# A change to a kernel

A Trainium2 kernel in raw Bass. Each change is traced through the code before it is run; then its result is given, and at the end why.

## The inputs

From the reference program:

~~~python
D_MODEL = 1024
BATCH = 1
SEQ = 1024
DEPTH = 2
DEC_BATCH = 8
DEC_SEQ = 16
PAST_LEN = 1024
CHUNK = 64
N_A = DEPTH // 2
N_B = DEPTH - N_A
HGRN_EXPAND = 128
A_WIDTH = D_MODEL
A_HEADS = A_WIDTH // HGRN_EXPAND
A_DK = HGRN_EXPAND
A_DV = A_WIDTH // A_HEADS
B_HEADS = 16
Q_LORA = 512
KV_LORA = 256
NOPE_DIM = 128
ROPE_DIM = 64
B_DV = 128
B_WIDTH = B_HEADS * B_DV
Q_BLOCK = 128
ROPE_BASE = 10000.0
EPS = 1e-6
NEG_INF = -1e30
ATTN_SCALE = (NOPE_DIM + ROPE_DIM) ** -0.5
ALPHA = (2 * DEPTH) ** 0.25
BETA = (8 * DEPTH) ** -0.25
kernel_name = 'hybrid_hgrn2_mla_yoco_stream_step'
_drawn_inputs = setup_inputs
def setup_inputs(seed: int = 0) -> dict:
    key = jax.random.key(seed)
    ks = jax.random.split(key, 20)
    nrm = lambda k, shp, s: jax.random.normal(k, shp, jnp.float32) * s
    return {
        'x_prompt': nrm(ks[0], (BATCH, SEQ, D_MODEL), 1.0),
        'x_sample': nrm(ks[1], (DEC_BATCH, DEC_SEQ, D_MODEL), 1.0),
        'state_hgrn': nrm(ks[2], (N_A, DEC_BATCH, A_HEADS, A_DK, A_DV), 0.5),
        'cache_ckv': nrm(ks[3], (DEC_BATCH, PAST_LEN, KV_LORA), 1.0),
        'cache_krope': nrm(ks[4], (DEC_BATCH, PAST_LEN, ROPE_DIM), 1.0),
        'w_in_a': nrm(ks[5], (N_A, D_MODEL, 4 * A_WIDTH), D_MODEL ** -0.5),
        'lb_gamma': nrm(ks[6], (N_A + 1, A_WIDTH), 0.1),
        'a_norm_g': 1.0 + nrm(ks[7], (N_A, A_DV), 0.02),
        'w_out_a': nrm(ks[8], (N_A, A_WIDTH, D_MODEL), BETA * A_WIDTH ** -0.5),
        'w_dkv': nrm(ks[9], (D_MODEL, KV_LORA + ROPE_DIM), D_MODEL ** -0.5),
        'kv_norm_g': 1.0 + nrm(ks[10], (KV_LORA,), 0.02),
        'w_uk': nrm(ks[11], (KV_LORA, B_HEADS, NOPE_DIM), KV_LORA ** -0.5),
        'w_uv': nrm(ks[12], (KV_LORA, B_HEADS, B_DV), KV_LORA ** -0.5),
        'w_in_b': nrm(ks[13], (N_B, D_MODEL, Q_LORA + B_WIDTH), D_MODEL ** -0.5),
        'q_norm_g': 1.0 + nrm(ks[14], (N_B, Q_LORA), 0.02),
        'w_uq': nrm(ks[15], (N_B, Q_LORA, B_HEADS * (NOPE_DIM + ROPE_DIM)), Q_LORA ** -0.5),
        'w_out_b': nrm(ks[16], (N_B, B_WIDTH, D_MODEL), BETA * B_WIDTH ** -0.5),
        'ln_g': 1.0 + nrm(ks[17], (DEPTH, D_MODEL), 0.02),
        'ln_b': nrm(ks[18], (DEPTH, D_MODEL), 0.02),
    }
def setup_inputs(seed=0):
    import zlib
    import numpy as np
    out = dict(_drawn_inputs(seed))
    spreads = {}
    factors = {'cache_ckv': 5.324,
     'cache_krope': 8.0,
     'a_norm_g': 8.0,
     'kv_norm_g': 2.73,
     'w_uk': 3.165,
     'q_norm_g': 8.0,
     'w_uq': 2.881}
    for name, (base, spread) in spreads.items():
        noise = np.random.default_rng([zlib.crc32(name.encode()), seed]).standard_normal(out[name].shape)
        drawn = base * np.exp(spread * noise) if base else spread * noise
        out[name] = jnp.asarray(drawn.astype(out[name].dtype))
    for name, factor in factors.items():
        out[name] = (out[name] * factor).astype(out[name].dtype)
    return out
~~~

## The kernel

This version passes the check below. Parts that the changes do not touch are left out, as marked.

~~~python
from contextlib import ExitStack
import numpy as np
import concourse.bass as bass
from concourse import mybir
F32 = mybir.dt.float32
F32R = mybir.dt.float32r
I32 = mybir.dt.int32
ACT = mybir.ActivationFunctionType
ALU = mybir.AluOpType
AX = mybir.AxisListType
P = 128
D = 1024
# ... lines 13 to 146 left out
def phase_mixer_a(nc, k, x_all):
# ... lines 148 to 150 left out
    with ExitStack() as ctx:
        m = Core(nc, ctx)
        sh = k.shared
        first = Arena(nc, (sh.base, sh.base + 6 * KD * P * 4))
# ... lines 155 to 336 left out
        def _(pe):
# ... lines 338 to 341 left out
            def step(i, h):
# ... lines 343 to 346 left out
                elif not (isinstance(h, int) and h == 1):
# ... lines 348 to 355 left out
                elif s in ("K0", "K1"):
# ... lines 357 to 359 left out
                elif s in ("C0", "C1"):
# ... lines 361 to 370 left out
                elif s in ("S0", "S1"):
# ... lines 372 to 376 left out
                elif s in ("O0", "O1"):
# ... lines 378 to 386 left out
                elif s in ("OT0", "OT1", "SOT"):
# ... lines 388 to 391 left out
                elif s == "SI":
# ... lines 393 to 395 left out
                elif s == "SO":
# ... lines 397 to 423 left out
            def body(h, proj, gla):
# ... lines 425 to 439 left out
                for c in range(4):
# ... lines 441 to 448 left out
                    elif gla:
# ... lines 450 to 626 left out
        def _(dve):
# ... lines 628 to 663 left out
            def body(h, proj, gla):
# ... lines 665 to 704 left out
                def gated(s, n):
                    dve.wait_ge(pe_did[s], h)
                    w = 4 * P if n < 2 else P
                    cols = slice(4 * P * n, 4 * P * n + w)
                    nc.vector.scalar_tensor_tensor(out=sg[:, cols], in0=bank(s)[:, 0:w], scalar=ang[:, 0:1], in1=sg[:, cols], op0=ALU.mult, op1=ALU.mult).then_inc(out_of[s], 1)
# ... lines 710 to 743 left out
                if gla:
# ... lines 745 to 750 left out
                    gated("OT0", 0)
# ... lines 752 to 767 left out
                if gla:
# ... lines 769 to 774 left out
                    gated("OT1", 1)
# ... lines 776 to 780 left out
                    gated("SOT", 2)
# ... lines 782 to 827 left out
def middle_programs(nc, k, m, kept_at, heads):
# ... lines 829 to 885 left out
    bank = k.bank
# ... lines 887 to 1014 left out
    def _(pe):
        def turn_tile(t):
# ... lines 1017 to 1019 left out
            elif t == 2:
                pe.wait_ge(sum_done, 4)
            elif t > 2:
# ... lines 1023 to 1027 left out
        for t in range(3, NT):
# ... lines 1029 to 1036 left out
            elif t == 7:
# ... lines 1038 to 1323 left out
    def bank_free(pe, b):
        if b < 3:
            pe.wait_ge(gate_out, HEADS - 1)
        elif b < 6:
            pe.wait_ge(gate_out, HEADS)
        elif b == 6:
# ... lines 1330 to 1334 left out
    block.S = dict(wh_ready=wh_ready, wl_ready=wl_ready, first_high=first_high, first_low=first_low, gh_ready=gh_ready, gl_ready=gl_ready,
                   y_done=y_done, sum_done=sum_done, stats_done=stats_done, mv_done=mv_done, rstd_step=rstd_step,
                   x_ready=x_ready, gain_done=gain_done)
# ... lines 1338 to 1341 left out
ORDER = [(0, 0), (0, 2), (0, 1), (0, 3), (1, 0), (1, 2), (1, 1), (1, 3)]
NG = len(ORDER)
UNITS = 2 * NG
def unit(u):
    return u // 4 * 2 + u % 2, u // 2 % 2
def place_of(u):
    G, half = unit(u)
    e, g = ORDER[G]
# ... lines 1350 to 1375 left out
def heads_programs(nc, k, m, kept_at):
# ... lines 1377 to 1405 left out
    bank = k.bank
    names = ("uq_loaded ukv_loaded wh_ready wl_ready table_loaded proj_done proj_high proj_out rope_cos rope_moved rope_sin rope_sum rq_high rq_out s_done masked max_done "
             "exp_done inv_done scale_go p_ready t_done t_high t_out pv_done o_out ql_stored qr_stored qs_ready").split()
    S = {n: m.sem("h_" + n) for n in names}
# ... lines 1410 to 1412 left out
    def gate_of(g, last):
        return last_gates[:, g % 2] if last and g >= NG - 2 else gate[:, g % 2]
# ... lines 1415 to 1427 left out
    def value_out(G):
        return bank[:, 7, G % 2 * GQ:G % 2 * GQ + GQ]
# ... lines 1430 to 1459 left out
    def _(sp):
# ... lines 1461 to 1467 left out
        def load_last_gates():
            for g in (NG - 2, NG - 1):
                e, qg = ORDER[g]
                sp.dma_start(last_gates[:, g % 2], rows("scratch_gate", PAIRS - 1, e)[:, GQ * qg:GQ * qg + GQ]).then_inc(last_gates_loaded, 16)
        def body(pr, first, last):
# ... lines 1473 to 1476 left out
            for g in range(NG):
                sp.wait_ge(S["o_out"], pr * 8 + g + 1)
                e, qg = ORDER[g]
                sp.dma_start(rows("scratch_og", pr, e)[:, GQ * qg:GQ * qg + GQ], gate_of(g, last)).then_inc(og_stored[g % 2], 16)
                if g + 2 < (NG - 2 if last else NG):
# ... lines 1482 to 1511 left out
    def _(pe):
        def W(v, a, c):
            return v(w_h)[:, a, c], v(w_l)[:, a, c]
        def proj(pr, s, first):
            i, b = step_of(s, first), place(s, first)
            earlier = [j for j in range(i) if place((FIRST_PROJ if first else PROJ)[j], first) == b]
            if s == ("R0" if first else "QA0"):
                pe.wait_ge(S["wl_ready"], pr * WPARTS + 4)
            if s == "KA0":
                pe.wait_ge(S["wl_ready"], pr * WPARTS + WPARTS)
            if earlier:
                pe.wait_ge(S["proj_out"], pr * NP + earlier[-1] + 1)
            elif first:
                k.bank_free(pe, b)
            elif b == 1:
                pe.wait_ge(S["proj_out"], pr * NP)
            elif b < 4:
                pe.wait_ge(S["exp_done"], pr * UNITS - 1 + b // 2)
            else:
                pe.wait_ge(S["t_out"], pr * len(TSTEPS))
            if s == "QL":
                pe.wait_ge(S["qs_ready"], pr * 2 + 2)
                for j in range(4):
                    e, a = j // 2, j % 2
                    mm = nc.tensor.matmul(bank[:, b, j * P:j * P + P], ukt[:, e, a * P:a * P + P], qs[:, e], start=True, stop=True)
            elif s[0] in "QR":
                tg = int(s[-1])
                cols = slice(tg * TG, tg * TG + TG)
                for a in range(4):
                    if s[0] == "R":
                        left = W(uq, a, slice(2 * NOPE, 2 * QD))
                    else:
                        o = NOPE * (s[1] == "B")
                        left = W(uq, a, slice(o, o + NOPE))
                    mm = product(nc, bank[:, b, 0:TG], left, (k.cq_h[:, a, cols], k.cq_l[:, a, cols]), a == 0, a == 3)
            elif s == "UT":
                for j in range(4):
                    e, a = j // 2, j % 2
                    mm = nc.tensor.transpose(bank[:, b, j * P:j * P + P], uk(w_raw)[:, a, e * P:e * P + P], k.ident[:])
            elif s[0] == "K":
                o, cols = P * (s[1] == "B"), slice(BANK * int(s[2]), BANK * int(s[2]) + BANK)
                for a in range(2):
                    mm = product(nc, bank[:, b], W(uk, a, slice(o, o + P)), (k.ct_h[:, a, cols], k.ct_l[:, a, cols]), a == 0, a == 1)
            else:
                for j in range(2):
                    cols = slice((2 * int(s[1]) + j) * P, (2 * int(s[1]) + j) * P + P)
                    for a in range(2):
                        mm = product(nc, bank[:, b, j * GQ:j * GQ + GQ], (k.ct_h[:, a, cols], k.ct_l[:, a, cols]), W(uv, a, slice(0, GQ)), a == 0, a == 1)
            mm.then_inc(S["proj_done"], 1)
        def scores(pr, u, first=False):
            e, qb, g = place_of(u)
            if u < 2:
                pe.wait_ge(S["proj_out"], pr * NP + (STEP["R1"] if u == 0 else step_of("V0", first)) + 1)
            else:
                pe.wait_ge(S["exp_done"], pr * UNITS + u - 1)
            if u in (0, 1, 5):
                pe.wait_ge(S["rq_out"], pr * 3 + (1, 2, 3)[min(u, 2)])
            if u in (8, 9, 13):
                pe.wait_ge(S["proj_out"], pr * NP + STEP[{8: "QB0", 9: "QB1", 13: "QB2"}[u]] + 1)
            q = slice(qb * P, qb * P + P)
            n = P * (qb + 1)
            w = n if n <= BANK else n // 2
            for c in range(n // w):
                out, kc = bank[:, 2 * (u % 2) + c, 0:w], slice(c * w, c * w + w)
                product(nc, out, (qn_h[:, e, q], qn_l[:, e, q]), (kt_h[:, e, kc], kt_l[:, e, kc]), True, False)
                nc.tensor.matmul(out, rq[:, e, q], k.kr_l[:, kc], start=False, stop=False)
                mm = nc.tensor.matmul(out, rq[:, e, q], k.kr_h[:, kc], start=False, stop=True)
            mm.then_inc(S["s_done"], 1)
        def turn(pr, u):
            e, qb, g = place_of(u)
            pe.wait_ge(S["p_ready"], pr * UNITS + u + 1)
            for i, (uu, place, w) in enumerate(TSTEPS):
                if uu != u:
                    continue
                if i >= TB:
                    pe.wait_ge(S["t_out"], pr * len(TSTEPS) + i - TB + 1)
                else:
                    pe.wait_ge(S["proj_out"], pr * NP + STEP[("V1", "V2", "V3")[i]] + 1)
                for j in range(w):
                    key = 2 * g + 1 - (place + j)
                    mm = nc.tensor.transpose(bank[:, 4 + i % TB, j * P:j * P + P], p[:, u % PB, key * P:(key + 1) * P], k.ident[:])
                mm.then_inc(S["t_done"], 1)
        def values(pr, G, first):
            e, g = ORDER[G]
            pe.wait_ge(S["t_out"], pr * len(TSTEPS) + last_turn(G // 2 * 4 + 2 + G % 2))
            if G == 0:
                pe.wait_ge(S["proj_out"], pr * NP + STEP["V3"] + 1)
            if G == 0 and first:
                k.bank_free(pe, 7)
            else:
                pe.wait_ge(S["o_out"], pr * NG + G)
            nb = 2 * (g + 1)
            order = [*range(1, nb), 0]
            for i in order:
                b, cols = nb - 1 - i, slice(e * P, e * P + P)
                q = slice(0 if i else P, GQ)
                mm = product(nc, value_out(G)[:, q], (v_h[:, b, cols], v_l[:, b, cols]),
                             (pt_h[G % 2][:, i, q], pt_l[G % 2][:, i, q]), i == 1, i == order[-1])
            mm.then_inc(S["pv_done"], 1)
        for s in FIRST_PROJ[:7]:
            proj(0, s, True)
        def body(pr, first, last):
            for s in ("UT", "V0", "R2") if first else ("UT", "V0"):
                proj(pr, s, first)
            scores(pr, 0)
            proj(pr, "V1", first)
            scores(pr, 1, first)
            for s in ("V2", "V3"):
                proj(pr, s, first)
            scores(pr, 2)
            for u in range(UNITS):
                if u in BESIDE and not (last and BESIDE[u][1]):
                    s, n = BESIDE[u]
                    proj(pr + n, s, first and not n)
                if last and KEYS_FROM <= u < KEYS_FROM + NKT - 1:
                    k.samples.turn_first(pe, u - KEYS_FROM)
                if u + 3 < UNITS:
                    scores(pr, u + 3)
                if u >= 4 and u % 4 < 2:
                    values(pr, u // 4 * 2 - 2 + u % 2, first)
                turn(pr, u)
            values(pr, NG - 2, first)
            if not last:
                proj(pr + 1, "R2", False)
            else:
                k.samples.turn_first(pe, NKT - 1)
            values(pr, NG - 1, first)
        pairs(pe, body)
    def split_high(act, pr, i):
        if i == 0:
            act.wait_ge(S["uq_loaded"], pr * 64 + 64)
            if not (isinstance(pr, int) and pr == 0):
                act.wait_ge(S["proj_done"], pr * NP - 1)
        if i == 4:
            act.wait_ge(S["ukv_loaded"], pr * 32 + 32)
        round_high(nc, piece(w_h, i), piece(w_raw, i)).then_inc(S["wh_ready"], 1)
    @block.scalar
    def _(act):
        def proj(pr, s, first):
            i, b = step_of(s, first), bank[:, place(s, first)]
            if s[0] == "R":
                tg = int(s[1])
                act.wait_ge(S["rope_sum"], pr * 3 + tg + 1)
                if first and tg == 0:
                    k.gates_stored(act)
                if tg == 2:
                    if not first:
                        act.wait_ge(S["qr_stored"], pr * 16)
                    nc.scalar.copy(qr[0:RD], rope_sums(tg)[:, :, SEQ - 2 * TG:TG])
                nc.scalar.activation(rq[0:RD, :, tg * TG:tg * TG + TG], rope_sums(tg), ACT.Identity, scale=SCALE).then_inc(S["rq_high"], 1)
                return
            act.wait_ge(S["proj_done"], pr * NP + i + 1)
            if s == "UT":
                nc.scalar.copy(flat(ukt[:]), b).then_inc(S["proj_high"], 1)
            elif s == "QL":
                if not first:
                    act.wait_ge(S["ql_stored"], pr * 16)
                nc.scalar.copy(flat(qlat[:]), b).then_inc(S["proj_high"], 1)
            elif s[0] == "Q":
                e, tg = "AB".index(s[1]), int(s[2])
                if tg == 2:
                    nc.scalar.copy(qs[:, e], b[:, SEQ - 2 * TG:TG]).then_inc(S["qs_ready"], 1)
                nc.scalar.activation(qn_h[:, e, tg * TG:tg * TG + TG], b[:, 0:TG], ACT.Identity, scale=SCALE).then_inc(S["proj_high"], 1)
            elif s[0] == "K":
                e, c = "AB".index(s[1]), int(s[2])
                round_high(nc, kt_h[:, e, c * BANK:(c + 1) * BANK], b).then_inc(S["proj_high"], 1)
            else:
                c = int(s[1])
                round_high(nc, flat(v_h[:, 2 * c:2 * c + 2]), b).then_inc(S["proj_high"], 1)
        def shift(pr, tg, first):
            act.wait_ge(S["rope_cos"], pr * 3 + tg + 1)
            x = bank[:, place(f"R{tg}", first), 0:TG]
            for a, b in ((0, 32), (32, 0), (64, 96), (96, 64)):
                last = nc.scalar.copy(rope_part(tg, 1)[b:b + 32], x[a:a + 32])
# ... lines 1686 to 1693 left out
        def turned(pr, u):
            for i, (uu, place, w) in enumerate(TSTEPS):
# ... lines 1696 to 1698 left out
                G, half = unit(u)
                if half == 0 and G >= 2 and place == 1:
                    act.wait_ge(S["pv_done"], pr * NG + G - 1)
                q = slice(half * P, half * P + P)
                round_high(nc, pt_h[G % 2][:, place:place + w, q], bank[:, 4 + i % TB, 0:w * P].rearrange("p (a q) -> p a q", a=w)).then_inc(S["t_high"], 1)
# ... lines 1704 to 1756 left out
    def _(dve):
# ... lines 1758 to 1778 left out
        def proj(pr, s, first):
            i, b = STEP[s], bank[:, place(s, first)]
            dve.wait_ge(S["proj_high"], pr * HIGHS + HIGH_COUNT[s])
            if s in ("UT", "QL"):
                dve.sem_inc(S["proj_out"], 1)
            elif s[0] == "Q":
                e, tg = "AB".index(s[1]), int(s[2])
                at = (slice(None), e, slice(tg * TG, tg * TG + TG))
                scaled_low(qn_l[at], b[:, 0:TG], qn_h[at]).then_inc(S["proj_out"], 1)
            elif s[0] == "K":
                e, c = "AB".index(s[1]), int(s[2])
                at = (slice(None), e, slice(c * BANK, (c + 1) * BANK))
                round_low(nc, kt_l[at], b, kt_h[at]).then_inc(S["proj_out"], 1)
            else:
                c = int(s[1])
                round_low(nc, flat(v_l[:, 2 * c:2 * c + 2]), b, flat(v_h[:, 2 * c:2 * c + 2])).then_inc(S["proj_out"], 1)
        def largest(pr, u):
            dve.wait_ge(S["s_done"], pr * UNITS + u + 1)
            n = P * (place_of(u)[1] + 1)
            b, end = (0, n) if n <= BANK else (1, n // 2)
            nc.vector.memset(bank[0:CH, 2 * (u % 2) + b, end - CH:end], MASKED).then_inc(S["masked"], 1)
            dve.wait_ge(S["masked"], pr * UNITS + u + 1)
            if u >= PB:
                dve.wait_ge(S["exp_done"], pr * UNITS + u - PB + 1)
            nc.vector.tensor_reduce(mx[:, u % PB], scores_of(u), AX.X if n <= BANK else AX.XY, ALU.max, negate=True).then_inc(S["max_done"], 1)
        def inverted(pr, u):
            dve.wait_ge(S["exp_done"], pr * UNITS + u + 1)
            nc.vector.reciprocal(rsum[:, u % PB], rsum[:, u % PB]).then_inc(S["inv_done"], 1)
        def turned(pr, u):
            for i, (uu, place, w) in enumerate(TSTEPS):
                if uu != u:
                    continue
                dve.wait_ge(S["t_high"], pr * len(TSTEPS) + i + 1)
                G, half = unit(u)
                at = (slice(None), slice(place, place + w), slice(half * P, half * P + P))
                round_low(nc, pt_l[G % 2][at], bank[:, 4 + i % TB, 0:w * P].rearrange("p (a q) -> p a q", a=w), pt_h[G % 2][at]).then_inc(S["t_out"], 1)
        def gated(pr, G, last):
            x = gate_of(G, last)
            dve.wait_ge(S["pv_done"], pr * NG + G + 1)
            if last and G >= NG - 2:
                dve.wait_ge(last_gates_loaded, 32)
            else:
                dve.wait_ge(gate_loaded[G % 2], pr * 64 + 16 * (G // 2) + 16)
            nc.vector.tensor_tensor(x, value_out(G), x, ALU.mult).then_inc(S["o_out"], 1)
        dve.wait_ge(S["table_loaded"], 32)
        cosines(0, 0, True)
        cosines(0, 1, True)
        sines(0, 0)
        sines(0, 1)
        proj(0, "QA0", True)
        rope_low(0, 0)
        proj(0, "QA1", True)
        rope_low(0, 1)
        for s in ("KA0", "KA1", "QA2"):
            proj(0, s, True)
        def body(pr, first, last):
            if first:
                dve.wait_ge(S["proj_out"], step_of("UT", first))
            for s in ("UT", "V0"):
                proj(pr, s, first)
            if first:
                cosines(pr, 2, first)
            largest(pr, 0)
            proj(pr, "V1", first)
            largest(pr, 1)
            if first:
                sines(pr, 2)
            proj(pr, "V2", first)
            inverted(pr, 0)
            proj(pr, "V3", first)
            rope_low(pr, 2)
            inverted(pr, 1)
            largest(pr, 2)
            for u in range(UNITS):
                if u % 2 == 0 and 0 < u and u + 2 < UNITS:
                    inverted(pr, u + 2)
                if u in BESIDE and not (last and BESIDE[u][1]):
                    s, n = BESIDE[u]
                    if s[0] == "R":
                        cosines(pr + 1, int(s[1]), False)
                    else:
                        proj(pr + n, s, first and not n)
                if last and KEYS_FROM <= u < KEYS_FROM + NKT - 1:
                    k.samples.first_keys_low(dve, u - KEYS_FROM)
                if (u % 2 or u == 0) and u + 2 < UNITS:
                    inverted(pr, u + 2)
                if u + 3 < UNITS:
                    largest(pr, u + 3)
                if u >= 4 and u % 4 < 2:
                    gated(pr, u // 4 * 2 - 2 + u % 2, last)
                if u in SPLITS and not last:
                    for i in SPLITS[u]:
                        split_low(dve, pr + 1, i)
                if u == UNITS - 1 and not last:
                    sines(pr + 1, 0)
                    gated(pr, NG - 2, last)
                turned(pr, u)
                if u == UNITS - 1 and last:
                    gated(pr, NG - 2, last)
            if not last:
                sines(pr + 1, 1)
                cosines(pr + 1, 2, False)
                rope_low(pr + 1, 0)
                rope_low(pr + 1, 1)
                gated(pr, NG - 1, last)
                sines(pr + 1, 2)
            else:
                k.samples.first_queries_low(dve)
                k.samples.first_keys_low(dve, NKT - 1)
                for n in range(NCP - 1):
                    k.samples.cache_low(dve, 0, 0, n)
                gated(pr, NG - 1, last)
        pairs(dve, body)
    def bank_free(pe, b):
        if b == 1:
            pe.wait_ge(S["proj_out"], PAIRS * NP)
        elif b < 4:
            pe.wait_ge(S["exp_done"], PAIRS * UNITS - 1 + b // 2)
        elif b < 7:
            pe.wait_ge(S["t_out"], PAIRS * len(TSTEPS))
        else:
            pe.wait_ge(S["o_out"], PAIRS * NG)
    block.bank_free = bank_free
    block.S, block.og_stored = S, og_stored
    block.split_high = lambda act, i: split_high(act, 0, i)
    block.split_low = lambda dve, i: split_low(dve, 0, i)
    return block
KB = PAST // P
KS = PAST + SLEN
KC = 352
KPAD = 3 * KC
QS = HEADS * SLEN
TURNS = ["W1", "W4", "W2", "W3", "K0", "K1", "K2", "K3", "K4", "K5", "K6", "W0"]
BEFORE = TURNS[:4]
NCP = 3
def samples_programs(nc, k, m, kept_at, heads):
    d = k.d
    block = Programs()
    kr_at = kept_at + 4 * (KEPT - 2 * SEQ)
    tables_end = heads.tables_at + 8 * T
    ends = nc.sbuf_top + 2 * KD * T * 4
    early = Arena(nc, (kept_at, kr_at))
    late = Arena(nc, (tables_end, ends), (kr_at, heads.weights_at))
    beside = Arena(nc, (heads.tables_at - 8 * T, heads.tables_at))
    spare = Arena(nc, (heads.weights_at, heads.stage_at - 2 * GQ * 4))
    ct_h, ct_l, kt_h, kt_l = [None] * 2, [None] * 2, [None] * 2, [None] * 2
    block.first_rows_at = kept_at
    ct_h[0], ct_l[0] = early.take("s_ct_h0", [2, KPAD], F32R), early.take("s_ct_l0", [2, KPAD], F32R)
    kt_h[0], kt_l[0] = early.take("s_kt_h0", [KPAD], F32R), early.take("s_kt_l0", [KPAD], F32R)
    q_h, q_l = early.take("s_q_h", [2, 2, QS], F32R), early.take("s_q_l", [2, 2, QS], F32R)
    kr_raw = early.take("s_kr_raw", [2, KB + 1, 2, RD])
    c_raw1 = early.take("s_c_raw1", [KB + 1, KVL])
    ql_raw = spare.take("s_ql_raw", [HEADS, 2, P])
    rq = spare.take("s_rq", [2, QS], F32R)
    qr_raw = Arena(nc, (heads.tables_at, tables_end)).take("s_qr_raw", [HEADS, P])
    c_raw = [k.stage[:, 0:(KB + 1) * KVL].rearrange("p (j e) -> p j e", e=KVL), c_raw1[:]]
    c_h, c_l = late.take("s_c_h", [2, KB + 1, KVL], F32R), late.take("s_c_l", [2, KB + 1, KVL], F32R)
    block.middle_at = late.regions[0][0]
    ct_h[1], ct_l[1] = late.take("s_ct_h1", [2, KPAD], F32R), late.take("s_ct_l1", [2, KPAD], F32R)
    kt_h[1], kt_l[1] = late.take("s_kt_h1", [KPAD], F32R), late.take("s_kt_l1", [KPAD], F32R)
    block.middle_end = late.regions[0][0]
    pt_h, pt_l = late.take("s_pt_h", [KB + 1, QS], F32R), late.take("s_pt_l", [KB + 1, QS], F32R)
    p = beside.take("s_p", [2, KPAD])
    olat = late.take("s_olat", [2, HEADS, P])
    gate = Arena(nc, (heads.tables_at, tables_end)).take("s_gate", [HEADS, P])
    mx = late.take("s_mx", [2, 1])
    rsum = late.take("s_rsum", [2, 1])
    bank = k.bank
    uv = flat(ql_raw[:].rearrange("p h a t -> p h (a t)")).rearrange("p (a e) -> p a e", a=2)
    names = ("q_loaded uv_loaded zeroed qh_ready ql_ready s_done masked max_done exp_done inv_done p_ready t_done t_high t_out "
             "o_done o_out ch_ready cl_ready uv_done uv_out og_stored").split()
    S = {n: m.sem("s_" + n) for n in names}
# ... lines 1951 to 2022 left out
    def _(pool):
        pool.wait_ge(heads.S["pv_done"], PAIRS * NG)
        pool.wait_ge(heads.S["o_out"], PAIRS * NG)
# ... lines 2026 to 2055 left out
    def _(pe):
# ... lines 2057 to 2080 left out
        def scores(i, par, qt, beside):
            q = slice(qt * P, qt * P + P)
            for n, c in enumerate((1, 2, 0) if qt == 0 else (0, 1, 2)):
                if qt == 0 and c == 0 and not (isinstance(i, int) and i < 2):
                    pe.wait_ge(S["o_out"], i - 1)
# ... lines 2086 to 2138 left out
        pe.wait_ge(S["o_out"], NSEQ - 1)
        values(NSEQ - 1, 1, None)
    def project_values(pe, j):
        if j == 0:
            pe.wait_ge(S["uv_loaded"], 32)
            pe.wait_ge(S["o_out"], NSEQ)
# ... lines 2145 to 2188 left out
    def _(act):
# ... lines 2190 to 2207 left out
        def exp(i, qt):
# ... lines 2209 to 2211 left out
            elif qt == 1 and not (isinstance(i, int) and i == 0):
# ... lines 2213 to 2218 left out
        def result(i):
# ... lines 2220 to 2222 left out
            o.then_inc(S["o_out"], 1)
# ... lines 2224 to 2385 left out
    block.S = S
    block.spare_at, block.late_at, block.kr_at = heads.weights_at, tables_end, kr_at
    return block
def output_programs(nc, k, m, kept_at, middle, heads, samples):
# ... lines 2390 to 2398 left out
    first = Arena(nc, (kept_at, samples.kr_at), (heads.stage_at, heads.stage_at + 4 * STAGE))
# ... lines 2400 to 2404 left out
        both = nc.alloc_sbuf_tensor_at(name, [P, 2] + shape, F32R, offset=at)
# ... lines 2406 to 2420 left out
    bank = k.bank
# ... lines 2422 to 2441 left out
    def _(sp):
# ... lines 2443 to 2456 left out
        sp.wait_ge(samples.S["o_out"], NSEQ)
# ... lines 2458 to 2502 left out
    def _(pe):
        def columns(t, kt):
# ... lines 2505 to 2508 left out
            elif t == 0 and kt % GP == GP - 1:
                mm.then_inc(part_done, 1)
        for kt in range(nk):
            pe.wait_ge(first_low, kt // GP + 1)
            pe.wait_ge(wl_ready, kt + 1)
            for t in range(first_tiles):
                if kt == 0 and t < first_tiles - 1:
                    continue
                if kt == 0:
                    pe.wait_ge(samples.S["o_out"], NSEQ)
# ... lines 2519 to 2717 left out
~~~

## The check

Each version is built for the chip and then run in the instruction-level simulator with its race detector on. The run must end, and the outputs must be finite and agree with the reference within bounds. A version can fail by a data race, a semaphore race, a deadlock, NaN or inf, wrong values, a read of memory that it has not written, or a refusal by the build. The simulator fills memory that was never written with NaN and refuses most reads of bytes that still belong to an earlier tile.

## Change 1, to the kernel above

~~~diff
--- before.py
+++ after.py
@@ -1598,8 +1598,8 @@
                 pe.wait_ge(S["proj_out"], pr * NP + STEP["V3"] + 1)
             if G == 0 and first:
                 k.bank_free(pe, 7)
-            else:
-                pe.wait_ge(S["o_out"], pr * NG + G)
+            elif G or not first:
+                pe.wait_ge(S["o_out"], pr * NG + G - 1)
             nb = 2 * (g + 1)
             order = [*range(1, nb), 0]
             for i in order:
~~~

### Trace

1. The diff has one hunk, in the PE function `values(pr, G, first)`. The branch for pairs and groups other than the first pair's G = 0 becomes `elif G or not first:`, and the threshold on `S["o_out"]` falls from `pr * NG + G` to `pr * NG + G - 1`. It touches semaphore `o_out`, PSUM bank 7 (`value_out`), and nothing else: no shape, SBUF tile or increment changes.

2. Branch coverage. For G = 0 with `first`, `k.bank_free(pe, 7)` is still taken. For every other case, `G or not first` is true, so no trip loses its wait altogether. Trip (pr 0, G 1) waits for 0, which is no wait; (0, 2) waits for 1; (0, 7) waits for 6; (1, 0) waits for 7. No negative value arises. A lower threshold on a monotone count incremented only by the printed DVE `gated` cannot create a deadlock.

3. Storage. `value_out(G)` is `bank[:, 7, G % 2 * GQ:G % 2 * GQ + GQ]`. Two consecutive groups use different halves of one bank, with all 128 partitions. Does group G overwrite bytes still unread? Group G's half was last read by `gated(G - 2)`, whose increment makes `o_out` equal pr·NG + G − 1. That is exactly the new threshold, so the bytes themselves are safe.

4. Accumulation flags. Does the `i == 1` start of group G spoil group G − 1? That start clears the bits of the whole bank. Matmuls complete in program order, so group G − 1 has finished accumulating by then, and clearing bits does not change its data. Values are not harmed through this route.

5. Bank sharing. `gated(pr, G - 1)` runs `nc.vector.tensor_tensor(x, value_out(G), x, ALU.mult)` for its own group, reading bank 7 on VectorE, and then increments `o_out`. The new threshold no longer includes that increment. The Trainium skill's page "PSUM — Partial Sum Buffer" states that a TensorE write and a VectorE read in the same bank and quadrant collide even at disjoint columns, and that the hardware does not arbitrate. Does some other wait still order the pair?

6. G = 1 in the first pair. PE at u = 4 runs `scores(7)`, `values(0)`, `turn(4)`; at u = 5 it runs any `BESIDE` projection, `scores(8)`, `values(1)`. DVE at u = 4 runs `largest(7)`, `gated(0)`, `turned(4)`. `gated(0)` waits for `pv_done` 1, so it starts only after `values(0)`.
   `scores(8)` waits `exp_done` ≥ 7, hence the exponent of unit 6, whose `largest(6)` is at DVE u = 3, before `gated(0)`. `turn(4)` waits `p_ready` 5, whose inversion `inverted(4)` sits at DVE u = 2. `values(1)` waits `t_out` through `last_turn(3)`, served by `turned(3)`, also before `gated(0)`. None of these covers the read.

7. Remaining possible cover for G = 1: the `t_out` or `proj_out` waits inside `turn(4)` and a `BESIDE` projection. `TSTEPS`, `TB` and `BESIDE` are left out, so this single trip is not settled by printed lines alone. Unit 4 has g = 1, at most four key blocks, and banks 4 to 6 serve the turns, so a lag of `TB` steps reaches back to earlier units.

8. A middle trip, G = 2: PE u = 8 runs `scores(11)` first, waiting `exp_done` 10, hence unit 9, whose `largest(9)` is at DVE u = 6, after `gated(1)` at u = 5. This trip is ordered. G = 3 at u = 9: `scores(12)` needs unit 10, whose `largest(10)` is at DVE u = 7, before `gated(2)` at u = 8. That trip is open in the same way as G = 1.

9. Last trip, G = 7. For a pair that is not last, DVE issues `gated(NG - 2)` before `turned(15)`, and `values(7)` waits `t_out` through unit 15. VectorE is strict FIFO, and the turn's completion follows the read; this closes. For the last pair the order is `turned(pr, u)` and then `gated(pr, NG - 2, last)`. PE runs `values(6)`, `k.samples.turn_first(pe, NKT - 1)`, `values(7)`. The `t_out` wait is met before `gated(6)` begins, and `o_out` 6 means only `gated(5)`. `turn_first` is not printed, so a wait inside it is unknown. Both `values(7)` and `gated(6)` are released by the end of `values(6)`.

10. Weighing. Byte overlap, accumulation, liveness and semaphore meaning all survive. What remains is TensorE writing one half of bank 7 while VectorE may read the other half, at G = 1, 3, 5 and the last pair's G = 7. The removed threshold was the printed line that separated them. The forecast is a PSUM bank conflict reported as a race; the residual doubt is whether the checker works by bank and whether an unprinted wait orders every trip.

Verdict before the run: it fails with a data race (chance of passing: 14 in 100).

### Result

The version failed with a data race.

~~~text
PsumBankConflict: PSUM bank conflict (core 0): DVE READ(ps) and the earlier PE WRITE(ps) both use PSUM bank 7, partitions 0-31, and nothing orders them: the earlier instruction is PE instruction #5494 and engine DVE is only synchronized with PE instructions through #5474.
Prior Instruction I-6901 :  PE Matmult out=[dt.float32@ps_set+3840:[[4096, 128], [1, 256]]] in=[dt.float32r@h_pt_h1_3428_set+1024:[[2048, 128], [1, 256]], dt.float32r@h_v_h_3413_set+256:[[2048, 128], [1, 128]]] start_tensor_calc=False stop_tensor_calc=False tile_size=(128, 128) tile_position=(0, 0) 
Current Instruction I-12681 : DVE TensorTensor wait:S[h_gate_loaded0]>=16 out=[dt.float32@h_gate_3415_set:[[512, 128], [1, 256]]] in=[dt.float32@ps_set+3584:[[4096, 128], [1, 256]], dt.float32@h_gate_3415_set:[[512, 128], [1, 256]]] op=AluOpType.mult  update:S[h_o_out]++1
~~~

## Why change 1 failed

Another version passed the same check. Against the failing version:

~~~diff
--- before.py
+++ after.py
@@ -1598,8 +1598,8 @@
                 pe.wait_ge(S["proj_out"], pr * NP + STEP["V3"] + 1)
             if G == 0 and first:
                 k.bank_free(pe, 7)
-            elif G or not first:
-                pe.wait_ge(S["o_out"], pr * NG + G - 1)
+            else:
+                pe.wait_ge(S["o_out"], pr * NG + G)
             nb = 2 * (g + 1)
             order = [*range(1, nb), 0]
             for i in order:
@@ -1862,9 +1862,11 @@
                     k.samples.first_keys_low(dve, u - KEYS_FROM)
                 if (u % 2 or u == 0) and u + 2 < UNITS:
                     inverted(pr, u + 2)
+                if u == 4:
+                    gated(pr, 0, last)
                 if u + 3 < UNITS:
                     largest(pr, u + 3)
-                if u >= 4 and u % 4 < 2:
+                if u > 4 and u % 4 < 2:
                     gated(pr, u // 4 * 2 - 2 + u % 2, last)
                 if u in SPLITS and not last:
                     for i in SPLITS[u]:
~~~

The message's DVE read starts at `ps_set+3584`, the first half of bank 7 (7 × 512). Its wait `h_gate_loaded0>=16` fits `pr * 64 + 16 * (G // 2) + 16` with pr 0 and G 0, so it is `gated(0)`. The PE write starts at 3840, 256 columns on, and reads `h_pt_h1`: an odd group's `values`, likely G = 1 of the first pair.

The changed wait `pr * NG + G - 1` is 0 there. PE can therefore begin `values(1)` while `gated(0)` still reads the other half. Of the PE's work, `gated(0)` itself waits only for `pv_done` 1, the end of `values(0)`, so it knows nothing of the later matmuls. Bytes are disjoint, but the bank and quadrant are shared. The deciding rule comes from the Trainium skill's PSUM page, and the message applies it: guard by bank × quadrant, not by address.

Hunk 1 restores `pr * NG + G`, so `values(1)` waits for `o_out` 1, the increment on that very read. This cures the fault.

A chip would be exposed too: the skill page measures TensorE-write against VectorE-read collisions at disjoint columns as error 1004, with mostly wrong read data, when the two engines' streams overlap in time. No chip run is shown.

The trace in hindsight. The forecast was right. Step 5 decided it, and step 6 found the trip: `scores(8)` needs exponents through unit 6, `largest(6)` is issued at DVE u = 3, `turned(3)` also at u = 3, and `gated(0)` only at u = 4. Recounted, these hold, as do the odd groups 3 and 5 and the ordered G = 2.

One clause is false: step 2 says that no trip loses its wait altogether, yet, as its own next sentence shows, trip (0, 1) waits for 0 and so loses it. Steps 6 and 7 also pass over one wait: `scores(8)` waits for `proj_out` through `STEP["QB0"]` as well, and the message shows that it does not order the read either.

Step 7 rested on the left-out `TSTEPS`, `TB` and `BESIDE`; the message settles that no such wait orders the likely G = 1 pair, and that the checker works by bank. G = 3, G = 5 and the last pair's G = 7 were not run to their own report; G = 7 also rests on unprinted `turn_first`. The passing version's restored threshold covers all of them.

To carry over. When a wait between TensorE writes and VectorE reads is loosened because the two use different column halves, check whether both halves lie in one PSUM bank and quadrant, and look for another wait that covers the neighbour's read.
